# A change to a kernel

A Trainium2 kernel in Tile. Each change is traced through the code before it is run; then its result is given, and at the end why.

## The inputs

From the reference program:

~~~python
D_MODEL = 1024
BATCH = 1
SEQ = 1024
DEPTH = 2
N_A = max(1, DEPTH // 2)
N_B = DEPTH - N_A
D_CONV = D_MODEL
CONV_K = 3
N_HEADS = 16
HEAD_DIM = D_MODEL // N_HEADS
D_ATTN = N_HEADS * HEAD_DIM
Q_BLOCK = 128
EPS = 1e-6
kernel_name = "yoco_shortconv_stickbreaking_adaln"
_drawn_inputs = setup_inputs
def setup_inputs(seed: int = 0) -> dict:
    key = jax.random.key(seed)
    ks = jax.random.split(key, 20)
    D = D_MODEL
    nrm = lambda k, shape, s: jax.random.normal(k, shape, jnp.float32) * s
    return {
        "x": nrm(ks[0], (BATCH, SEQ, D), 1.0),
        "c": nrm(ks[1], (BATCH, D), 1.0),
        "a_mod_w": nrm(ks[2], (N_A, D, 3 * D), 0.02),
        "a_mod_b": nrm(ks[3], (N_A, 3 * D), 0.01),
        "a_norm_g": 1.0 + nrm(ks[4], (N_A, D), 0.02),
        "a_w_in": nrm(ks[5], (N_A, D, 4 * D_CONV), D ** -0.5),
        "a_conv_w": nrm(ks[6], (N_A, CONV_K, D_CONV), CONV_K ** -0.5),
        "a_w_out": nrm(ks[7], (N_A, D_CONV, D), D_CONV ** -0.5),
        "kv_mod_w": nrm(ks[8], (D, 2 * D), 0.02),
        "kv_mod_b": nrm(ks[9], (2 * D,), 0.01),
        "kv_norm_g": 1.0 + nrm(ks[10], (D,), 0.02),
        "w_kv": nrm(ks[11], (D, 2 * D_ATTN), D ** -0.5),
        "b_mod_w": nrm(ks[12], (N_B, D, 3 * D), 0.02),
        "b_mod_b": nrm(ks[13], (N_B, 3 * D), 0.01),
        "b_norm_g": 1.0 + nrm(ks[14], (N_B, D), 0.02),
        "b_w_qz": nrm(ks[15], (N_B, D, 2 * D_ATTN), D ** -0.5),
        "b_w_out": nrm(ks[16], (N_B, D_ATTN, D), D_ATTN ** -0.5),
        "final_norm_g": 1.0 + nrm(ks[17], (D,), 0.02),
    }
def setup_inputs(seed=0):
    import zlib
    import numpy as np
    out = dict(_drawn_inputs(seed))
    spreads = {}
    factors = {'a_mod_b': 3.91,
     'a_norm_g': 3.72,
     'kv_mod_b': 8.0,
     'kv_norm_g': 8.0,
     'b_mod_b': 8.0,
     'b_norm_g': 8.0,
     'final_norm_g': 2.885}
    for name, (base, spread) in spreads.items():
        noise = np.random.default_rng([zlib.crc32(name.encode()), seed]).standard_normal(out[name].shape)
        drawn = base * np.exp(spread * noise) if base else spread * noise
        out[name] = __import__('jax').numpy.asarray(drawn.astype(out[name].dtype))
    for name, factor in factors.items():
        out[name] = (out[name] * factor).astype(out[name].dtype)
    return out
~~~

## The kernel

This version passes the check below.

~~~python
import math
from contextlib import ExitStack
import concourse.bass as bass
import concourse.tile as tile
from concourse import mybir
from concourse._compat import with_exitstack
from concourse.masks import make_identity, make_upper_triangular
F32 = mybir.dt.float32
F32R = mybir.dt.float32r
AF = mybir.ActivationFunctionType
ALU = mybir.AluOpType
AX = mybir.AxisListType.X
P = 128
D = 1024
T = 1024
KT = D // P
HALF = 512
NH = T // HALF
DH = 64
NPAIR = 8
EPS = 1e-6
NSFX = 5
SPILL = NPAIR - 2
EARLY = 4
WARM = (6, 6, 3)
WARM_X = 8
REST = (0, 0, 4, 0, 0, 0, 0, 0)
CHUNKS = ((0, 512), (512, 768), (768, 1024))
C_C, C_AB, C_KVB, C_BB, C_AG, C_KVG, C_BG, C_FG, C_CW = 0, 8, 32, 48, 72, 80, 88, 96, 104
@with_exitstack
def decoder_kernel(ctx, tc, vecs, xT, a_mod, kv_mod, b_mod, w_in, w_out_a, w_kv, w_qz, w_out_b, outT):
    nc = tc.nc
    PSUM = bass.MemoryType.PSUM
    const = ctx.enter_context(tc.tile_pool(name="const", bufs=1))
    wpool = ctx.enter_context(tc.tile_pool(name="wpool", bufs=1))
    xk = ctx.enter_context(tc.tile_pool(name="xk", bufs=16))
    dram = ctx.enter_context(tc.tile_pool(name="dram", bufs=1, space=bass.MemoryType.DRAM))
    psum = ctx.enter_context(tc.tile_pool(name="psum", bufs=1, space=PSUM))
    PS_BUFS = {"mm": 2, "z": 2, "tr": 2, "o": 2}
    seq = [0]
    def ps_tile(tag):
        return psum.tile([P, HALF], F32, name=f"ps_{tag}", tag=tag, bufs=PS_BUFS[tag])
    def ps_any():
        tags = ("mm", "z", "tr")
        seq[0] += 1
        return ps_tile(tags[seq[0] % len(tags)])
    vec = const.tile([P, 128], F32, name="vec")
    nc.sync.dma_start(vec, vecs)
    ident = const.tile([P, P], F32, name="ident")
    make_identity(nc, ident)
    floor = const.tile([P, HALF + P], F32, name="floor")
    nc.gpsimd.memset(floor[:, :HALF], 0.0)
    make_upper_triangular(nc, floor[:, HALF:])
    minus = const.tile([P, 1], F32, name="minus")
    nc.gpsimd.memset(minus, -1.0)
    cs = const.tile([P, 8], F32, name="cs")
    nc.scalar.activation(cs, vec[:, C_C:C_C + 8], AF.Sigmoid)
    nc.vector.tensor_mul(cs, cs, vec[:, C_C:C_C + 8])
    one = const.tile([P, 1], F32, name="one")
    nc.gpsimd.memset(one, 1.0)
    x1_dram = dram.tile([KT, P, T], F32, name="x1_dram")
    og_dram = [dram.tile([NPAIR, P, T], F32, name=f"og_{part}") for part in ("hi", "lo")]
    def raw_tile():
        return wpool.tile([P, KT * P], F32, name="raw", tag="raw", bufs=3)
    def sum_groups(out, src):
        n = src.shape[1] // P
        for c0 in range(0, n, 4):
            w = min(4, n - c0)
            ps = ps_tile("o")
            for i in range(w):
                nc.tensor.transpose(ps[:, i * P:(i + 1) * P], src[:, (c0 + i) * P:(c0 + i + 1) * P], ident)
            nc.vector.tensor_reduce(out[:, c0:c0 + w], ps[:, :w * P].rearrange("p (n k) -> p n k", k=P), AX, ALU.add)
            yield slice(c0, c0 + w)
    def column_sums(out, src):
        for _ in sum_groups(out, src):
            pass
    def column_totals(terms, n):
        ps = ps_tile("o")[:, :n]
        for k, (src, factor) in enumerate(terms):
            for i in range(n):
                nc.tensor.matmul(ps[:, i:i + 1], lhsT=src[:, i * P:(i + 1) * P], rhs=factor,
                                 start=(k == 0 and i == 0), stop=(k == len(terms) - 1 and i == n - 1))
        return ps
    def gemv(w, part, stage=None):
        acc = tmp.tile([P, D], F32, name="gacc", tag="gacc", bufs=1)
        width = D if stage else HALF
        for kt in range(KT):
            for c0 in range(0, D, width):
                raw = stage() if stage else tmp.tile([P, HALF], F32, name="graw", tag="graw", bufs=3)
                nc.sync.dma_start(raw, w[kt * P:(kt + 1) * P, part * D + c0:part * D + c0 + width])
                sl = slice(c0, c0 + width)
                if kt == 0:
                    nc.vector.tensor_scalar(acc[:, sl], raw, cs[:, 0:1], None, op0=ALU.mult)
                else:
                    nc.vector.scalar_tensor_tensor(acc[:, sl], raw, cs[:, kt:kt + 1], acc[:, sl],
                                                   op0=ALU.mult, op1=ALU.add)
        return acc
    def warm(src, n):
        for _ in range(n):
            nc.tensor.matmul(ps_tile("z")[:, :P], lhsT=src[:, :P], rhs=src[:, :P], start=True, stop=True)
    def mod_vec(w, part, bias_col, name, stage=None, gain_col=None):
        acc = gemv(w, part, stage)
        s = const.tile([P, 8], F32, name="gsum", tag="gsum", bufs=2)
        v = const.tile([P, 8], F32, name=name)
        b0 = bias_col + 8 * part
        for c in sum_groups(s, acc):
            nc.vector.tensor_add(v[:, c], s[:, c], vec[:, b0 + c.start:b0 + c.stop])
            if gain_col is not None:
                nc.vector.scalar_tensor_tensor(v[:, c], v[:, c], 1.0, vec[:, gain_col + c.start:gain_col + c.stop],
                                               op0=ALU.add, op1=ALU.mult)
        return v
    def split(hi, lo, full, lo_eng):
        nc.scalar.activation(hi, full, AF.Copy)
        lo_eng.tensor_tensor(lo, full, hi.bitcast(F32), op=ALU.subtract)
    def load_weights(src, gain=None, hi_tag="whi", lo_tag="wlo", pool=None, bufs=2, stage=None, shift=None):
        raw = (stage or raw_tile)()
        nc.sync.dma_start(raw, src)
        hi = (pool or wpool).tile([P, KT * P], F32R, name="whi", tag=hi_tag, bufs=bufs)
        lo = (pool or wpool).tile([P, KT * P], F32R, name="wlo", tag=lo_tag, bufs=bufs)
        terms = raw if gain is None else scaled(raw, gain, shift)
        split(hi, lo, raw, nc.gpsimd)
        return terms, hi, lo
    def scaled(raw, gain, shift):
        terms = shift_terms(raw, shift)
        raw3 = raw.rearrange("p (k n) -> p k n", k=KT)
        nc.vector.tensor_tensor(raw3, raw3, gain.unsqueeze(2).broadcast_to([P, KT, P]), op=ALU.mult)
        return terms
    def shift_terms(raw, shift):
        acc = const.tile([P, P], F32, name="bacc", tag="bacc", bufs=3)
        nc.vector.tensor_scalar(acc, raw[:, 0:P], shift[:, 0:1], None, op0=ALU.mult)
        for kt in range(1, KT):
            nc.vector.scalar_tensor_tensor(
                acc, raw[:, kt * P:(kt + 1) * P], shift[:, kt:kt + 1], acc, op0=ALU.mult, op1=ALU.add)
        return acc
    def shift_bias(acc, tag):
        bias = const.tile([P, 1], F32, name="bias", tag="bias", bufs=8)
        ps = ps_tile(tag)
        nc.tensor.transpose(ps[:, :P], acc, ident)
        nc.vector.tensor_reduce(bias, ps[:, :P], AX, ALU.add)
        return bias
    def linear(ps, w, ah, al, sl, kts=range(KT)):
        hi, lo = w
        for kt in kts:
            wh, wl = hi[:, kt * P:(kt + 1) * P], lo[:, kt * P:(kt + 1) * P]
            nc.tensor.matmul(ps, lhsT=wh, rhs=ah[kt][:, sl], start=(kt == kts[0]), stop=False)
            nc.tensor.matmul(ps, lhsT=wh, rhs=al[kt][:, sl], start=False, stop=False)
            nc.tensor.matmul(ps, lhsT=wl, rhs=ah[kt][:, sl], start=False, stop=(kt == kts[-1]))
    def rms_columns(ssq, lo_t=0, hi_t=T, more=None, total=None):
        n = (hi_t - lo_t) // P
        v = const.tile([P, 8], F32, name="rv", tag="rv", bufs=2)[:, :n]
        y = const.tile([P, 8], F32, name="ry", tag="ry", bufs=2)[:, :n]
        t = const.tile([P, 8], F32, name="rt", tag="rt", bufs=2)[:, :n]
        if total is not None:
            pass
        elif more is None:
            column_sums(v, ssq[:, lo_t:hi_t])
            total = v
        else:
            total = column_totals([(ssq[:, lo_t:hi_t], one), (more, one)], n)
        nc.vector.tensor_scalar(v, total, 1.0 / D, EPS, op0=ALU.mult, op1=ALU.add)
        I32 = mybir.dt.int32
        nc.vector.tensor_scalar(t.bitcast(I32), v.bitcast(I32), 1, None, op0=ALU.arith_shift_right)
        nc.vector.tensor_scalar(y.bitcast(I32), t.bitcast(I32), -1.0, float(0x5F3759DF), op0=ALU.mult, op1=ALU.add)
        for _ in range(3):
            nc.vector.tensor_mul(t, y, y)
            nc.vector.scalar_tensor_tensor(t, t, -0.5, v, op0=ALU.mult, op1=ALU.mult)
            nc.vector.scalar_tensor_tensor(y, t, 1.5, y, op0=ALU.add, op1=ALU.mult)
        return y
    def row_block(y, c0, w):
        pb = ps_tile("o")
        for i in range(w):
            nc.tensor.transpose(pb[:, i * P:(i + 1) * P], y[:, c0 + i:c0 + i + 1].broadcast_to([P, P]), ident)
        return pb[:, :w * P]
    def rms_rows(y, rbc, lo_t=0, hi_t=T):
        n = (hi_t - lo_t) // P
        for c0 in range(0, n, 4):
            w = min(4, n - c0)
            nc.vector.tensor_copy(rbc[:, lo_t + c0 * P:lo_t + (c0 + w) * P], row_block(y, c0, w))
    def rms_scale(ssq, rbc, lo_t=0, hi_t=T):
        rms_rows(rms_columns(ssq, lo_t, hi_t), rbc, lo_t, hi_t)
    def halves():
        return [slice(h * HALF, (h + 1) * HALF) for h in range(NH)]
    papw = ExitStack()
    yk = papw.enter_context(tc.tile_pool(name="yk", bufs=16))
    tmp = papw.enter_context(tc.tile_pool(name="tmpa", bufs=1))
    def stile():
        return tmp.tile([P, HALF], F32, name="s", tag="s", bufs=10)
    rbc_a = const.tile([P, T], F32, name="rbc", tag="rbc", bufs=1)
    def ytile():
        return xk.tile([P, T], F32, name="stage", tag="xk")
    M_B, M_C, M_U, M_Z = 0, 1, 2, 3
    def gain_half(c, out):
        acc = tmp.tile([P, HALF], F32, name="hacc", tag="graw", bufs=3)
        cols = slice(D + c * HALF, D + (c + 1) * HALF)
        for kt in range(0, KT, 2):
            raw = ytile()
            nc.sync.dma_start(raw.rearrange("p (k n) -> p k n", k=2),
                              a_mod[kt * P:(kt + 2) * P, cols].rearrange("(k p) n -> p k n", p=P))
            for k, sl in enumerate(halves()):
                if kt + k == 0:
                    nc.vector.tensor_scalar(acc, raw[:, sl], cs[:, 0:1], None, op0=ALU.mult)
                else:
                    nc.vector.scalar_tensor_tensor(acc, raw[:, sl], cs[:, kt + k:kt + k + 1], acc,
                                                   op0=ALU.mult, op1=ALU.add)
            if c == 0 and kt // 2 < len(WARM):
                warm(raw, WARM[kt // 2])
            if kt + 2 < KT:
                yield
        column_sums(out, acc)
        b0 = C_AB + KT + 4 * c
        nc.vector.tensor_add(out, out, vec[:, b0:b0 + 4])
        nc.vector.scalar_tensor_tensor(out, out, 1.0, vec[:, C_AG + 4 * c:C_AG + 4 * c + 4], op0=ALU.add, op1=ALU.mult)
        yield
    gain_a = [const.tile([P, 4], F32, name=f"gain_a{c}") for c in range(2)]
    for _ in gain_half(0, gain_a[0]):
        pass
    rest = gain_half(1, gain_a[1])
    first = {M_C: load_weights(w_in[M_C * KT], stage=ytile)}
    xh, xl = [], []
    ssq = ps_tile("o")[:, :KT]
    for kt in range(KT):
        xr = ytile()
        nc.sync.dma_start(xr, xT[kt * P:(kt + 1) * P, :])
        if kt == 0:
            warm(xr, WARM_X)
        h = yk.tile([P, T], F32R, name="xh", tag="yk")
        l = yk.tile([P, T], F32R, name="xl", tag="yk")
        for sl in halves() if kt < 2 else (slice(0, T),):
            g = gain_a[kt // 4][:, kt % 4:kt % 4 + 1]
            nc.scalar.activation(h[:, sl], xr[:, sl], AF.Copy, scale=g)
            nc.vector.scalar_tensor_tensor(l[:, sl], xr[:, sl], g, h[:, sl].bitcast(F32), op0=ALU.mult, op1=ALU.subtract)
        xh.append(h)
        xl.append(l)
        if kt == 0:
            first[M_U] = load_weights(w_in[M_U * KT], stage=ytile)
        nc.scalar.activation(xr, xr, AF.Square)
        with tc.high_priority():
            for i in range(KT):
                nc.tensor.matmul(ssq[:, i:i + 1], lhsT=xr[:, i * P:(i + 1) * P], rhs=one,
                                 start=(kt == 0 and i == 0), stop=(kt == KT - 1 and i == KT - 1))
        if kt == 3:
            raw_b = ytile()
            nc.sync.dma_start(raw_b, w_in[M_B * KT])
        for _ in range(REST[kt]):
            next(rest)
        if kt == 3:
            hi_b, lo_b = (tmp.tile([P, 2 + T], F32R, name="wb", tag="v", bufs=2)[:, :T] for _ in range(2))
            split(hi_b, lo_b, raw_b, nc.gpsimd)
            first[M_B] = raw_b, hi_b, lo_b
    def lin(w):
        out = []
        for sl in halves():
            ps = ps_any()
            linear(ps, w, xh, xl, sl)
            out.append(ps)
        return out
    for m in (M_C, M_U):
        pss = lin(first[m][1:])
        first[m] = first[m][0], [stile() for _ in pss]
        for s, ps in zip(first[m][1], pss):
            nc.scalar.activation(s, ps, AF.Copy)
    with tc.high_priority():
        y_a = rms_columns(None, total=ssq)
        shift_a = mod_vec(a_mod, 0, C_AB, "shift_a", ytile)
        rms_rows(y_a, rbc_a)
    first[M_B] = first[M_B][0], lin(first[M_B][1:])
    def modulated(x, gain, rms, shift, hi, lo):
        nc.vector.scalar_tensor_tensor(x, x, gain, rms, op0=ALU.mult, op1=ALU.mult)
        nc.scalar.activation(hi, x, AF.Identity, bias=shift)
        nc.vector.scalar_tensor_tensor(lo, x, shift, hi.bitcast(F32), op0=ALU.add, op1=ALU.subtract)
    nh = [xk.tile([P, T], F32R, name="nh", tag="xk") for _ in range(KT)]
    nl = [xk.tile([P, T], F32R, name="nl", tag="xk") for _ in range(KT)]
    with tc.high_priority():
        for sl in halves():
            for kt in range(KT):
                x = stile()
                nc.sync.dma_start(x, xT[kt * P:(kt + 1) * P, sl])
                modulated(x, gain_a[kt // 4][:, kt % 4:kt % 4 + 1], rbc_a[:, sl], shift_a[:, kt:kt + 1],
                          nh[kt][:, sl], nl[kt][:, sl])
    PARTS = [("gate_a", a_mod, 2, C_AB, None), ("shift_kv", kv_mod, 0, C_KVB, None),
             ("gain_kv", kv_mod, 1, C_KVB, C_KVG), ("shift_b", b_mod, 0, C_BB, None),
             ("gain_b", b_mod, 1, C_BB, C_BG), ("gate_b", b_mod, 2, C_BB, None)]
    mods = {}
    def late(m):
        if m in first:
            raw, pss = first[m]
        else:
            w = load_weights(w_in[m * KT])
            raw, pss = w[0], lin(w[1:])
        out = []
        bias = shift_bias(shift_terms(raw, shift_a), "o")
        for sl, ps in zip(halves(), pss):
            s = ps if m in (M_C, M_U) else stile()
            nc.vector.tensor_mul(s, ps, rbc_a[:, sl])
            nc.scalar.activation(s, s, AF.Identity, bias=bias)
            out.append(s)
        return out
    def proj(m, j):
        if j == 0:
            return late(m)
        w = load_weights(w_in[m * KT + j])[1:]
        out = []
        for sl in halves():
            ps = ps_any()
            linear(ps, w, nh, nl, sl)
            out.append(ps)
        return out
    yh, yl = [], []
    for j in range(KT):
        def cw(i):
            c0 = C_CW + i * KT + j
            return vec[:, c0:c0 + 1]
        v = tmp.tile([P, 2 + T], F32, name="v", tag="v", bufs=2)
        nc.vector.memset(v[:, 0:2], 0.0)
        yh_j = yk.tile([P, T], F32R, name="yh", tag="yk")
        yl_j = yk.tile([P, T], F32R, name="yl", tag="yk")
        sc = proj(M_C, j)
        if j > 0:
            for h, ps in enumerate(sc):
                sc[h] = stile()
                nc.scalar.activation(sc[h], ps, AF.Copy)
        su = proj(M_U, j)
        if j == 0:
            ready = proj(M_B, 0), proj(M_Z, 0)
        cvs = []
        for h in range(NH):
            o = h * HALF
            nc.vector.tensor_mul(v[:, 2 + o:2 + o + HALF], su[h], sc[h])
            cv = stile()
            nc.scalar.activation(cv, v[:, 2 + o:2 + o + HALF], AF.Copy, scale=cw(2))
            nc.vector.scalar_tensor_tensor(cv, v[:, 1 + o:1 + o + HALF], cw(1), cv, op0=ALU.mult, op1=ALU.add)
            nc.vector.scalar_tensor_tensor(cv, v[:, o:o + HALF], cw(0), cv, op0=ALU.mult, op1=ALU.add)
            cvs.append(cv)
        sb = ready[0] if j == 0 else proj(M_B, j)
        for h in range(NH):
            nc.vector.tensor_mul(cvs[h], sb[h], cvs[h])
        sz = ready[1] if j == 0 else proj(M_Z, j)
        for h, sl in enumerate(halves()):
            sg = stile()
            nc.scalar.activation(sg, sz[h], AF.Sigmoid)
            nc.vector.tensor_mul(sg, sz[h], sg)
            nc.gpsimd.tensor_tensor(sg, sg, cvs[h], op=ALU.mult)
            split(yh_j[:, sl], yl_j[:, sl], sg, nc.gpsimd)
        yh.append(yh_j)
        yl.append(yl_j)
        if 2 <= j < 2 + len(PARTS):
            name, w, part, bcol, gcol = PARTS[j - 2]
            mods[name] = mod_vec(w, part, bcol, name, gain_col=gcol)
    rbc_b = const.tile([P, T], F32, name="rbc", tag="rbc", bufs=1)
    x1h = [xk.tile([P, T], F32R, name="x1h", tag="xk") for _ in range(KT)]
    x1l = [xk.tile([P, T], F32R, name="x1l", tag="xk") for _ in range(KT)]
    for sl in halves():
        ssq1 = tmp.tile([P, HALF], F32, name="ssq1", tag="graw", bufs=3)
        xs = []
        for j in range(KT):
            w = load_weights(w_out_a[j])[1:]
            xr = stile()
            xs.append(xr)
            nc.sync.dma_start(xr, xT[j * P:(j + 1) * P, sl])
            ps = ps_any()
            linear(ps, w, yh, yl, sl)
            nc.vector.scalar_tensor_tensor(xr, ps, mods["gate_a"][:, j:j + 1], xr, op0=ALU.mult, op1=ALU.add)
            nc.sync.dma_start(x1_dram[j, :, sl], xr)
            if j == 0:
                nc.scalar.activation(ssq1, xr, AF.Square)
            else:
                sq = tmp.tile([P, HALF], F32, name="sq1", tag="graw", bufs=3)
                nc.scalar.activation(sq, xr, AF.Square)
                nc.vector.tensor_add(ssq1, ssq1, sq)
        rms_scale(ssq1, rbc_b[:, sl], 0, HALF)
        for kt, x in enumerate(xs):
            nc.vector.tensor_mul(x, x, rbc_b[:, sl])
            split(x1h[kt][:, sl], x1l[kt][:, sl], x, nc.vector if sl.start and kt % 2 else nc.gpsimd)
        if sl.start == 0:
            def first_raw(raw, w, m):
                nc.sync.dma_start(raw, w)
                return raw, scaled(raw, mods["gain_" + m], mods["shift_" + m])
            firsts = [
                first_raw(tmp.tile([P, D], F32, name="raw1", tag="gacc", bufs=1), w_kv[0], "kv"),
                first_raw(tmp.tile([P, 2 + T], F32, name="raw1", tag="v", bufs=2)[:, :T], w_qz[0], "b"),
                first_raw(raw_tile(), w_kv[NPAIR], "kv")]
    def parts(raw, pool=wpool, tags=("whi", "wlo"), bufs=2):
        hi, lo = (pool.tile([P, KT * P], F32R, name=n, tag=t, bufs=bufs) for n, t in zip(("whi", "wlo"), tags))
        split(hi, lo, raw, nc.gpsimd)
        return hi, lo
    first_w = [parts(raw) for raw, _ in firsts[:2]]
    papw.close()
    att = ctx.enter_context(tc.tile_pool(name="att", bufs=1, reuse_waits="tile"))
    sfx = [att.tile([P, T + 1], F32, name=f"sfx{i}") for i in range(NSFX)]
    for t in sfx:
        nc.vector.memset(t[:, T:], 1.0)
    nrow = [0]
    vt = att.tile([P, 1 + HALF], F32, name="vt")
    def next_sfx():
        nrow[0] += 1
        return sfx[nrow[0] % NSFX]
    def prepared(src, gain, shift):
        terms, hi, lo = load_weights(src, gain, shift=shift)
        return with_bias((hi, lo), terms)
    def with_bias(w, terms):
        bias = []
        def late():
            if not bias:
                bias.append(shift_bias(terms, "mm"))
            return bias[0]
        return w, late
    def projected(w, sl, ps_get=lambda: ps_tile("mm")):
        ps = ps_get()
        linear(ps, w, x1h, x1l, sl)
        return ps
    def half(a):
        return slice(a * DH, (a + 1) * DH)
    def project_qkv(p):
        def qk_tile(name):
            return att.tile([P, T], F32R, name=name, tag="qk", bufs=10)
        def move(dst, src):
            nc.sync.dma_start(dst.bitcast(F32), src.bitcast(F32))
        def evacuate(src, bias, hi, lo):
            bias = bias()
            nc.scalar.activation(hi, src, AF.Identity, bias=bias)
            nc.vector.scalar_tensor_tensor(lo, src, bias, hi.bitcast(F32), op0=ALU.add, op1=ALU.subtract)
        A, B = half(0), half(1)
        kl = [qk_tile("kl") for _ in range(2)]
        kh = [qk_tile("kh") for _ in range(2)]
        def keys(sl, t, bias):
            evacuate(t, bias, kh[0][:, sl], kl[0][:, sl])
            for k in (kh, kl):
                move(k[1][A, sl], k[0][B, sl])
                move(k[1][B, sl], k[0][B, sl])
                move(k[0][B, sl], k[0][A, sl])
        qq = [qk_tile("qq") for _ in range(2)]
        def queries(sl, t, bias):
            ql = att.tile([P, HALF], F32, name="ql", tag="pt", bufs=2).bitcast(F32R)
            evacuate(t, bias, qq[0][:, sl], ql)
            move(qq[1][B, sl], qq[0][B, sl])
            move(qq[1][A, sl], ql[B])
            move(qq[0][B, sl], ql[A])
        vv = []
        def values(sl, src, bias):
            if sl.start == 0:
                nc.gpsimd.memset(vt[:, :1], 0.0)
            else:
                nc.gpsimd.tensor_copy(vt[:, :1], vt[:, HALF:])
            nc.scalar.activation(vt[:, 1:], src, AF.Identity, bias=bias())
            t = att.tile([P, HALF], F32, name="dv", tag="pt", bufs=2)
            nc.gpsimd.tensor_tensor(t, vt[:, :HALF], vt[:, 1:], op=ALU.subtract)
            ps = ps_tile("tr")
            for i in range(4):
                nc.tensor.transpose(ps[:, i * P:(i + 1) * P], t[:, i * P:(i + 1) * P], ident)
            v = att.tile([P, 4, 4, DH], F32R, name="vv", tag="vv", bufs=4)
            src = ps.rearrange("p (b a d) -> p b a d", b=4, a=2)
            nc.scalar.activation(v[:, :, 0::3, :], src, AF.Copy)
            nc.vector.tensor_tensor(v[:, :, 1:3, :], src, v[:, :, 0::3, :].bitcast(F32), op=ALU.subtract)
            vv.append(v)
        if p == 0:
            first_w.append(parts(firsts[2][0], att, ("vv", "vv"), 4))
            (kw, kb), (qw, qb), (vw, vb) = (with_bias(w, terms) for w, (_, terms) in zip(first_w, firsts))
            for sl in halves():
                keys(sl, projected(kw, sl, ps_any), kb)
                queries(sl, projected(qw, sl, ps_any), qb)
                values(sl, projected(vw, sl, ps_any), vb)
        else:
            kw, kb = prepared(w_kv[p], mods["gain_kv"], mods["shift_kv"])
            for sl in halves():
                keys(sl, projected(kw, sl), kb)
            qw, qb = prepared(w_qz[p], mods["gain_b"], mods["shift_b"])
            for sl in halves():
                queries(sl, projected(qw, sl), qb)
            vw, vb = prepared(w_kv[NPAIR + p], mods["gain_kv"], mods["shift_kv"])
            for sl in halves():
                values(sl, projected(vw, sl), vb)
        return [(kh[a], kl[a], qq[a]) for a in range(2)], vv
    SC = 1.0 / math.sqrt(DH)
    def attention(p, heads, vv):
        o = att.tile([P, T], F32, name="o", tag="o", bufs=2)
        for a in range(2):
            kh, kl, qq = heads[a]
            own, oth = half(a), half(1 - a)
            for g in range(4):
                if g % 2 == 0:
                    ops = ps_tile("o")
                ocol = (g % 2) * 2 * P
                first = True
                sf = [next_sfx() for _ in range(2)]
                for c in reversed(range(g // 2 + 1)):
                    c0 = c * HALF
                    rows = []
                    for r in range(2):
                        i = 2 * g + r
                        n = (i + 1) * P
                        w = min(HALF, n - c0)
                        qs = slice(i * P, (i + 1) * P)
                        zps = ps_tile("z")
                        nc.tensor.matmul(zps[:, :w], lhsT=qq[:, qs], rhs=kh[:, c0:c0 + w], start=True, stop=False)
                        nc.tensor.matmul(zps[:, :w], lhsT=qq[:, qs], rhs=kl[:, c0:c0 + w], start=False, stop=True)
                        s0 = T - n + c0
                        om = sf[r][:, s0:s0 + w]
                        nc.scalar.activation(om, zps[:, :w], AF.Sigmoid, scale=-SC)
                        rev = om[:, ::-1]
                        z0 = HALF + P - w if s0 + w == T else 0
                        nc.vector.tensor_tensor_scan(rev, rev, floor[:, z0:z0 + w][:, ::-1], sf[r][:, s0 + w:s0 + w + 1],
                                                     op0=ALU.mult, op1=ALU.max)
                        rows.append(om)
                    for jp in reversed(range(2 * c, min(2 * c + 2, g + 1))):
                        last = jp == g
                        w = 384 if last else 512
                        tp = ps_tile("tr")
                        blocks = [(2 * jp, 0), (2 * jp, 1)] + ([(2 * jp + 1, 1)] if last else [(2 * jp + 1, 0), (2 * jp + 1, 1)])
                        for s, (jb, r) in enumerate(blocks):
                            nc.tensor.transpose(tp[:, s * P:(s + 1) * P], rows[r][:, jb * P - c0:(jb + 1) * P - c0], ident)
                        ah = att.tile([P, HALF], F32R, name="ah", tag="ah", bufs=2)
                        al = att.tile([P, HALF], F32R, name="al", tag="al", bufs=2)
                        nc.scalar.activation(ah[:, :w], tp[:, :w], AF.Identity, bias=minus)
                        nc.vector.scalar_tensor_tensor(al[:, :w], tp[:, :w], -1.0, ah[:, :w].bitcast(F32),
                                                       op0=ALU.add, op1=ALU.subtract)
                        for jj in range(2):
                            jb = 2 * jp + jj
                            vs = vv[jb // 4][:, jb % 4, 2 * a:2 * a + 2, :].rearrange("p a d -> p (a d)")
                            if last and jj == 1:
                                rs, cols = slice(2 * P, 3 * P), slice(ocol + P, ocol + 2 * P)
                            else:
                                rs, cols = slice(jj * 2 * P, (jj + 1) * 2 * P), slice(ocol, ocol + 2 * P)
                            end = jp == 0 and jj == 1
                            nc.tensor.matmul(ops[:, cols], lhsT=vs, rhs=ah[:, rs], start=first, stop=False)
                            nc.tensor.matmul(ops[:, cols], lhsT=vs, rhs=al[:, rs], start=False, stop=end)
                            first = False
                if g % 2 == 1:
                    sl = slice((g // 2) * HALF, (g // 2 + 1) * HALF)
                    nc.scalar.activation(o[own, sl], ops[oth, :], AF.Copy)
                    nc.vector.tensor_add(o[own, sl], ops[own, :], o[own, sl])
        return o
    def silu_z(p):
        w, bias = prepared(w_qz[NPAIR + p], mods["gain_b"], mods["shift_b"])
        out = []
        for sl in halves():
            ps = projected(w, sl)
            t = att.tile([P, HALF], F32, name="sgb", tag="sz", bufs=3)
            nc.scalar.activation(t, ps, AF.Sigmoid, bias=bias())
            nc.vector.scalar_tensor_tensor(t, ps, bias(), t, op0=ALU.add, op1=ALU.mult)
            out.append((sl, t))
        return out
    def gate(p, o, pts):
        for sl, t in pts:
            nc.gpsimd.tensor_tensor(o[:, sl], o[:, sl], t, op=ALU.mult)
    cur = project_qkv(0)
    for p in range(NPAIR):
        o = attention(p, *cur)
        if p + 1 < NPAIR:
            sz = silu_z(p)
            gate(p, o, sz)
            if p < SPILL:
                for sl, t in sz:
                    nc.scalar.activation(t.bitcast(F32R), o[:, sl], AF.Copy)
                    nc.gpsimd.tensor_tensor(o[:, sl].bitcast(F32R), o[:, sl], t, op=ALU.subtract)
                    nc.sync.dma_start(og_dram[0][p, :, sl], t)
                    nc.sync.dma_start(og_dram[1][p, :, sl], o[:, sl])
            else:
                o_before = o
            cur = project_qkv(p + 1)
    sz = silu_z(NPAIR - 1)
    def og_split(full):
        h = xk.tile([P, T], F32R, name="oh", tag="xk")
        l = xk.tile([P, T], F32R, name="ol", tag="xk")
        split(h, l, full, nc.vector)
        oh.append(h)
        ol.append(l)
    def residual(j):
        x2 = att.tile([P, T], F32, name="x2", tag="qk", bufs=10)
        nc.sync.dma_start(x2, x1_dram[j])
        return x2
    def add_out(x2, j, sl, w, kts):
        ps = ps_any()[:, :sl.stop - sl.start]
        linear(ps, w, oh, ol, sl, kts)
        nc.vector.scalar_tensor_tensor(x2[:, sl], ps, mods["gate_b"][:, j:j + 1], x2[:, sl], op0=ALU.mult, op1=ALU.add)
    oh, ol = [], []
    ws = [load_weights(w_out_b[0])[1:]]
    for p in range(SPILL):
        for parts, src, name in ((oh, og_dram[0], "oh"), (ol, og_dram[1], "ol")):
            t = xk.tile([P, T], F32R, name=name, tag="xk")
            nc.sync.dma_start(t.bitcast(F32), src[p])
            parts.append(t)
    x2 = []
    for j in range(EARLY):
        if j > 0:
            ws.append(load_weights(w_out_b[j])[1:])
        x2.append(residual(j))
        for sl in halves():
            add_out(x2[j], j, sl, ws[j], range(SPILL))
    og_split(o_before)
    gate(NPAIR - 1, o, sz)
    og_split(o)
    last_w = {kt: load_weights(w_out_b[:, :, kt * P:(kt + 1) * P].rearrange("j p n -> p j n"))[1:]
              for kt in range(SPILL, KT)}
    ssq2 = att.tile([P, T], F32, name="ssq2", tag="o", bufs=2)
    rbc_c = const.tile([P, T], F32, name="rbc", tag="rbc", bufs=1)
    def squares(j, sl, keep=False):
        sq = None
        if j == 0:
            nc.scalar.activation(ssq2[:, sl], x2[j][:, sl], AF.Square)
        else:
            sq = att.tile([P, HALF], F32, name="sq2", tag="sz", bufs=3)[:, :sl.stop - sl.start]
            nc.scalar.activation(sq, x2[j][:, sl], AF.Square)
            if not keep:
                nc.vector.tensor_add(ssq2[:, sl], ssq2[:, sl], sq)
        nc.scalar.activation(x2[j][:, sl], x2[j][:, sl], AF.Copy, scale=vec[:, C_FG + j:C_FG + j + 1])
        return sq
    for j in range(EARLY):
        for sl in halves():
            ps = ps_any()
            k = slice(j * P, (j + 1) * P)
            for kt in range(SPILL, KT):
                hi, lo = last_w[kt]
                nc.tensor.matmul(ps, lhsT=hi[:, k], rhs=oh[kt][:, sl], start=(kt == SPILL), stop=False)
                nc.tensor.matmul(ps, lhsT=hi[:, k], rhs=ol[kt][:, sl], start=False, stop=False)
                nc.tensor.matmul(ps, lhsT=lo[:, k], rhs=oh[kt][:, sl], start=False, stop=(kt == KT - 1))
            nc.vector.scalar_tensor_tensor(x2[j][:, sl], ps, mods["gate_b"][:, j:j + 1], x2[j][:, sl],
                                           op0=ALU.mult, op1=ALU.add)
            squares(j, sl)
    def finish(sl):
        rms_scale(ssq2, rbc_c, sl.start, sl.stop)
        for j in range(KT):
            eng = nc.vector if j % 3 == 2 else nc.gpsimd
            eng.tensor_tensor(x2[j][:, sl], x2[j][:, sl], rbc_c[:, sl], op=ALU.mult)
            nc.sync.dma_start(outT[j * P:(j + 1) * P, sl], x2[j][:, sl])
    def finish_last(sl, sq):
        w = sl.stop - sl.start
        scale = row_block(rms_columns(ssq2, sl.start, sl.stop, sq), 0, w // P)
        for j in range(0, KT, 2):
            out = att.tile([P, 2, w], F32, name="out", tag=("ah", "al")[j // 2 % 2], bufs=2)
            for i in range(2):
                nc.vector.tensor_tensor(out[:, i], x2[j + i][:, sl], scale, op=ALU.mult)
            nc.sync.dma_start(outT[j * P:(j + 2) * P, sl].rearrange("(j p) t -> p j t", p=P), out)
    ws = {}
    for c, (a, b) in enumerate(CHUNKS):
        sl = slice(a, b)
        for j in range(EARLY, KT):
            if c == 0:
                ws[j] = load_weights(w_out_b[j], None, "vv", "vv", att, 4)[1:] if j >= KT - 2 else load_weights(w_out_b[j])[1:]
                x2.append(residual(j))
            add_out(x2[j], j, sl, ws[j], range(KT))
            sq = squares(j, sl, c == len(CHUNKS) - 1 and j == KT - 1)
        if c < len(CHUNKS) - 1:
            finish(sl)
        else:
            finish_last(sl, sq)
def kernel(**inputs):
    import numpy as np
    import concourse.bacc as bacc
    from concourse.bass_utils import run_bass_kernel_spmd
    g = {k: np.asarray(v) for k, v in inputs.items()}
    def cols(v):
        return v.reshape(-1, P).T
    def tiles(w):
        n = w.shape[1]
        return np.ascontiguousarray(w.reshape(KT, P, n // P, P).transpose(2, 1, 0, 3)).reshape(n // P, P, KT * P)
    vecs = np.concatenate([
        cols(g["c"]), cols(g["a_mod_b"]), cols(g["kv_mod_b"]), cols(g["b_mod_b"]), cols(g["a_norm_g"]),
        cols(g["kv_norm_g"]), cols(g["b_norm_g"]), cols(g["final_norm_g"]), cols(g["a_conv_w"]),
    ], axis=1)
    arrays = {
        "vecs": np.ascontiguousarray(vecs),
        "xT": np.ascontiguousarray(g["x"][0].T),
        "a_mod": np.ascontiguousarray(g["a_mod_w"][0]),
        "kv_mod": np.ascontiguousarray(g["kv_mod_w"]),
        "b_mod": np.ascontiguousarray(g["b_mod_w"][0]),
        "w_in": tiles(g["a_w_in"][0]),
        "w_out_a": tiles(g["a_w_out"][0]),
        "w_kv": tiles(g["w_kv"]),
        "w_qz": tiles(g["b_w_qz"][0]),
        "w_out_b": tiles(g["b_w_out"][0]),
    }
    nc = bacc.Bacc("TRN2", target_bir_lowering=False, num_devices=1)
    args = [nc.dram_tensor(k, a.shape, mybir.dt.from_np(a.dtype), kind="ExternalInput").ap()
            for k, a in arrays.items()]
    out = nc.dram_tensor("outT", (D, T), F32, kind="ExternalOutput").ap()
    with tile.TileContext(nc, schedule_with_timeline_sim=True) as tc:
        decoder_kernel(tc, *args, out)
    r = run_bass_kernel_spmd(nc, [arrays], core_ids=[0])
    return np.ascontiguousarray(r.results[0]["outT"].T)[None]
~~~

## The check

Each version is built for the chip and then run in the instruction-level simulator with its race detector on. The run must end, and the outputs must be finite and agree with the reference within bounds. A version can fail by a data race, a semaphore race, a deadlock, NaN or inf, wrong values, a read of memory that it has not written, or a refusal by the build. The simulator fills memory that was never written with NaN and refuses most reads of bytes that still belong to an earlier tile. Tile gives a tile its slot at its first write; tiles of one tag take their slots in the order in which the code first writes them, while other ready work may be reordered; a deadlock over slots is found when the kernel is built.

## Change 1, to the kernel above

~~~diff
--- before.py
+++ after.py
@@ -38,6 +38,7 @@
     psum = ctx.enter_context(tc.tile_pool(name="psum", bufs=1, space=PSUM))
     PS_BUFS = {"mm": 2, "z": 2, "tr": 2, "o": 2}
     seq = [0]
+    last = {}
     def ps_tile(tag):
         return psum.tile([P, HALF], F32, name=f"ps_{tag}", tag=tag, bufs=PS_BUFS[tag])
     def ps_any():
@@ -169,7 +170,7 @@
     def row_block(y, c0, w):
         pb = ps_tile("o")
         for i in range(w):
-            nc.tensor.transpose(pb[:, i * P:(i + 1) * P], y[:, c0 + i:c0 + i + 1].broadcast_to([P, P]), ident)
+            last["pe"] = nc.tensor.transpose(pb[:, i * P:(i + 1) * P], y[:, c0 + i:c0 + i + 1].broadcast_to([P, P]), ident)
         return pb[:, :w * P]
     def rms_rows(y, rbc, lo_t=0, hi_t=T):
         n = (hi_t - lo_t) // P
@@ -263,20 +264,24 @@
         y_a = rms_columns(None, total=ssq)
         shift_a = mod_vec(a_mod, 0, C_AB, "shift_a", ytile)
         rms_rows(y_a, rbc_a)
+    spread = last["pe"]
     first[M_B] = first[M_B][0], lin(first[M_B][1:])
     def modulated(x, gain, rms, shift, hi, lo):
         nc.vector.scalar_tensor_tensor(x, x, gain, rms, op0=ALU.mult, op1=ALU.mult)
         nc.scalar.activation(hi, x, AF.Identity, bias=shift)
-        nc.vector.scalar_tensor_tensor(lo, x, shift, hi.bitcast(F32), op0=ALU.add, op1=ALU.subtract)
+        last["row"] = nc.vector.scalar_tensor_tensor(lo, x, shift, hi.bitcast(F32), op0=ALU.add, op1=ALU.subtract)
     nh = [xk.tile([P, T], F32R, name="nh", tag="xk") for _ in range(KT)]
     nl = [xk.tile([P, T], F32R, name="nl", tag="xk") for _ in range(KT)]
     with tc.high_priority():
         for sl in halves():
             for kt in range(KT):
                 x = stile()
-                nc.sync.dma_start(x, xT[kt * P:(kt + 1) * P, sl])
+                last["load"] = nc.sync.dma_start(x, xT[kt * P:(kt + 1) * P, sl])
                 modulated(x, gain_a[kt // 4][:, kt % 4:kt % 4 + 1], rbc_a[:, sl], shift_a[:, kt:kt + 1],
                           nh[kt][:, sl], nl[kt][:, sl])
+            if sl.start == 0:
+                first_rows = last["row"]
+    last_rows, last_load = last["row"], last["load"]
     PARTS = [("gate_a", a_mod, 2, C_AB, None), ("shift_kv", kv_mod, 0, C_KVB, None),
              ("gain_kv", kv_mod, 1, C_KVB, C_KVG), ("shift_b", b_mod, 0, C_BB, None),
              ("gain_b", b_mod, 1, C_BB, C_BG), ("gate_b", b_mod, 2, C_BB, None)]
@@ -286,12 +291,19 @@
             raw, pss = first[m]
         else:
             w = load_weights(w_in[m * KT])
-            raw, pss = w[0], lin(w[1:])
+            with tc.issue_after(spread.ins):
+                raw, pss = w[0], lin(w[1:])
         out = []
-        bias = shift_bias(shift_terms(raw, shift_a), "o")
+        bias = const.tile([P, 1], F32, name="bias", tag="bias", bufs=8)
+        pb = ps_tile("o")[:, :1]
+        for kt in range(KT):
+            nc.tensor.matmul(pb, lhsT=raw[:, kt * P:(kt + 1) * P], rhs=shift_a[:, kt:kt + 1],
+                             start=(kt == 0), stop=(kt == KT - 1))
+        nc.vector.tensor_copy(bias, pb)
         for sl, ps in zip(halves(), pss):
             s = ps if m in (M_C, M_U) else stile()
-            nc.vector.tensor_mul(s, ps, rbc_a[:, sl])
+            with tc.issue_after(first_rows.ins):
+                nc.vector.tensor_mul(s, ps, rbc_a[:, sl])
             nc.scalar.activation(s, s, AF.Identity, bias=bias)
             out.append(s)
         return out
@@ -345,7 +357,8 @@
         yl.append(yl_j)
         if 2 <= j < 2 + len(PARTS):
             name, w, part, bcol, gcol = PARTS[j - 2]
-            mods[name] = mod_vec(w, part, bcol, name, gain_col=gcol)
+            with tc.issue_after(last_load.ins), tc.issue_after(last_rows.ins):
+                mods[name] = mod_vec(w, part, bcol, name, gain_col=gcol)
     rbc_b = const.tile([P, T], F32, name="rbc", tag="rbc", bufs=1)
     x1h = [xk.tile([P, T], F32R, name="x1h", tag="xk") for _ in range(KT)]
     x1l = [xk.tile([P, T], F32R, name="x1l", tag="xk") for _ in range(KT)]
~~~

### Trace

**1. The diff, hunk by hunk.**
- `last = {}` is a Python dict and touches no memory.
- `row_block` keeps the handle of its last transpose as `last["pe"]`.
- `spread` is that handle after `rms_rows(y_a, rbc_a)`. `modulated` and the x loads record handles too, giving `first_rows` (vector, half 0, kt=7), `last_rows` (vector, half 1, kt=7) and `last_load` (sync).
- `late`: the matmuls of `lin` are queued behind `spread` when m is not in `first`. The bias becomes eight fp32 matmuls into `pb`, tag "o", [128,1], plus a vector copy. Each `tensor_mul` is queued behind `first_rows`.
- The `mod_vec` calls at j=2..7 are queued behind `last_load` and `last_rows`.

**2. Names.** `last["pe"]` is set in `row_block`, whose first call is in `rms_rows(y_a, rbc_a)`, just before `spread = last["pe"]`. With n=8 that makes two blocks of four transposes, so `spread` is the eighth. In `attention`, `last = jp == g` binds a name local to that function; it neither reads nor damages the outer dict. `row_block` is called later from `finish_last` and only overwrites the entry. `first_rows` is bound when `sl.start == 0`, the first trip, before `late` runs. `pb` in `late` is local. Each edge starts at an instruction traced after its target, so the edges alone form no cycle.

**3. Value of the new bias.** The old path: `shift_terms` gave acc[p,n] = Σ_kt raw[p, kt·128+n]·shift[p,kt]; the transpose and reduction summed over p. The new path: `lhsT=raw[:, kt*P:(kt+1)*P]` [128,128] with `rhs=shift_a[:, kt:kt+1]` [128,1] gives Σ_p raw[p, kt·128+n]·shift[p,kt] at output partition n. Accumulating kt=0..7 gives the same sum on the same partition. Both operands are F32, as in `column_totals`, so no reduced-precision format enters. `raw` is unscaled for these loads, because `scaled` is called on none of them; `split` only reads it.

**4. PSUM flags and bank.** `start` is set at kt=0 and `stop` at kt=7. The Trainium skill's PSUM page says the first matmul of a group must clear the has_written bits over its bank, and that a second such group open in that bank would break the sum. `ps_tile("o")` is [128,512] F32, 2 KiB, a whole bank, so only this group lives there. The output is column 0 over all 128 partitions, and the copy reads exactly that column. Vector may read PSUM, and `bias` is in SBUF. The first writer of `bias` is now `tensor_copy`; the later `activation(... bias=bias)` reads it under the same name. Tag "bias" has 8 buffers and these are its first four tiles.

**5. Is the writer of `shift_a` complete?** `mod_vec` writes columns 0:4 then 4:8. The bias matmuls read all eight singly, and tile tracking supplies the data dependencies.

**6. Tag "xk": can `first_rows` wait on something that waits on `first_rows`?** There are 16 slots. Three raws (C, U, B) live there and are last read in `late`, whose code follows the nh/nl writes. Once the other stage tiles go, 13 slots serve nh0, nl0, ..., nl5, nh6. nl6, nh7 and nl7 wait for the three raws. `first_rows` writes nl7, so it needs all three freed.

The new edge holds each `tensor_mul` in `late` until `first_rows`. Does freeing raw B or raw U need one of those products? The readers of raw B are `split` and the eight bias matmuls; those need `shift_a` and an "o" bank. The "o" tiles of C, U and B come in that order with two buffers: C and U take both, and B needs C's `tensor_copy`. That copy stands outside `issue_after(first_rows.ins)`, and needs only `pb` and a free bias slot. So C's copy, U's copy and B's matmuls proceed without any product. The raws free, nl7 gets its slot, `first_rows` runs, and the products follow. No cycle closes.

**7. Tag "s", 10 slots.** C and U hold four until j=0's `v` product. The 16 x tiles share six. x0 to x5 take them; x6 waits for x0's lo. In half 0 each x ends with its own lo, which needs only xk slots. In half 1 nh and nl already exist, so x8..x15 rotate. B's two and Z's two s tiles are first written after the sixteen x tiles in code order, so their products already sit after the tail of the x chain. The `first_rows` edge adds a wait on something earlier than that. C and U multiply in place, in slots already held.

**8. PSUM tags around the held products.** The `ps_any` counter gives C z,tr; U mm,z; B tr,mm; Z z,tr. C and U are evacuated by ScalarE copies with no new edge. B then holds one tr and one mm; Z one z and one tr, so tr is full at two and the others have a spare. The delayed readers are the products, and by step 6 `first_rows` needs neither mm, z nor tr. j=1's C takes mm and z, both free.

**9. Z behind `spread`.** `spread` needs `y_a` (from `ssq`), and two "o" banks. None needs Z's PSUM or weights. `load_weights` is outside the block, and its whi/wlo slots come back after the C projection, as U holds the second. xh and xl in "yk" stay until Z's matmuls finish; yh_j is first written later. The "v" pair of hi_b and lo_b is freed by B's projection, which is not held. Nothing in `spread`'s chain waits on these.

**10. `mod_vec` behind two handles.** For j=2..7, its sync loads follow `last_load` and its vector work follows `last_rows`. Those finish nh and nl, which j=1's projections already need. The "graw" and "gacc" tiles take slots at their first writes, now later; the x chain uses "s" and "xk" only. The transposes in `sum_groups` are on the PE, so these edges do not touch them; they wait for data from `gacc`.

**11. Data ordering.** The added edges carry no semaphore, and nothing leans on them for data: `tensor_mul` reads ps and `rbc_a` through tracked tiles, as do the matmuls. The removed vector reads of raw become PE reads, and they are accessors of the same tile, so the slot is released only after them.

**12. Weighing.** The riskiest access is the PE reading raw in `late` while nl7 waits for that slot with the products held behind `first_rows`. It is closed by `nc.vector.tensor_copy(bias, pb)` standing outside the held block. The rest is bookkeeping or ordering along program order. The printed lines do not show the builder's handling of `.ins`, but this use matches its stated purpose. A pass is expected.

Verdict before the run: it passes the check (chance of passing: 88 in 100).

### Result

The version passed the check. It also gave the right result on a Trainium2 chip.

## Why change 1 passed

A near version deadlocked:

~~~text
DeadlockException: Deadlock detected!
Tile graw_1340 (needed by I-1341, InstDMACopy from kernel.py::91) is waiting for a slot of tag 'graw' (without tag= or offset=, a tile's tag is its name) of pool 'tmpa' (bufs=3); all of that tag's slots are held by graw_1331, graw_1334, graw_1337.
Tile nl_580 (needed by I-616, InstTensorScalarPtr from kernel.py::272) is waiting for a slot of tag 'xk' of pool 'xk' (bufs=16); all of that tag's slots are held by nh_566, nh_567, nh_568, nh_569, nh_570, nh_571, nh_572, nl_574, nl_575, nl_576, nl_577, nl_578, nl_579, stage_156, stage_187, stage_274.
[cut]
~~~

From that version to this one:

~~~diff
--- before.py
+++ after.py
@@ -277,10 +277,10 @@
             for kt in range(KT):
                 x = stile()
-                nc.sync.dma_start(x, xT[kt * P:(kt + 1) * P, sl])
+                last["load"] = nc.sync.dma_start(x, xT[kt * P:(kt + 1) * P, sl])
                 modulated(x, gain_a[kt // 4][:, kt % 4:kt % 4 + 1], rbc_a[:, sl], shift_a[:, kt:kt + 1],
                           nh[kt][:, sl], nl[kt][:, sl])
             if sl.start == 0:
                 first_rows = last["row"]
-    last_rows = last["row"]
+    last_rows, last_load = last["row"], last["load"]
     PARTS = [("gate_a", a_mod, 2, C_AB, None), ("shift_kv", kv_mod, 0, C_KVB, None),
              ("gain_kv", kv_mod, 1, C_KVB, C_KVG), ("shift_b", b_mod, 0, C_BB, None),
@@ -295,6 +295,10 @@
                 raw, pss = w[0], lin(w[1:])
         out = []
-        with tc.issue_after(last_rows.ins):
-            bias = shift_bias(shift_terms(raw, shift_a), "o")
+        bias = const.tile([P, 1], F32, name="bias", tag="bias", bufs=8)
+        pb = ps_tile("o")[:, :1]
+        for kt in range(KT):
+            nc.tensor.matmul(pb, lhsT=raw[:, kt * P:(kt + 1) * P], rhs=shift_a[:, kt:kt + 1],
+                             start=(kt == 0), stop=(kt == KT - 1))
+        nc.vector.tensor_copy(bias, pb)
         for sl, ps in zip(halves(), pss):
             s = ps if m in (M_C, M_U) else stile()
@@ -354,5 +358,5 @@
         if 2 <= j < 2 + len(PARTS):
             name, w, part, bcol, gcol = PARTS[j - 2]
-            with tc.issue_after(last_rows.ins):
+            with tc.issue_after(last_load.ins), tc.issue_after(last_rows.ins):
                 mods[name] = mod_vec(w, part, bcol, name, gain_col=gcol)
     rbc_b = const.tile([P, T], F32, name="rbc", tag="rbc", bufs=1)
~~~

The rule is in the code plus the message: a slot of tag 'xk' comes back only when every reader of its tile has run, so no such reader may be queued behind work that needs that slot.

The nh and nl tiles need 16 slots of 'xk', but the raws of C, U and B still hold three. The message shows it: seven nh, six nl and three stage tiles fill all 16, and nl_580 waits.

In the near version the vector reads in `shift_terms(raw, shift_a)` stood under `issue_after(last_rows.ins)`. `last_rows` itself needs every nl tile, so the circle closes. Here the raws are read by the bias matmuls and `split`; those matmuls and `nc.vector.tensor_copy(bias, pb)` stand outside any edge, so the three slots free.

The message also shows graw_1340 waiting, with three graw tiles held. Their vector readers were behind `last_rows` while the loads were not; likely such a load could also stand on the sync queue ahead of an x load. `issue_after(last_load.ins)` now puts the loads after the x loads. Whether either change alone would be enough: not run.

The trace in hindsight. The forecast was right. Step 6 decided it: its 13 slots, nh0 to nh6 and nl0 to nl5, beside three raws, match the seven nh, six nl and three stage tiles in the message, and nl_580 is the nl6 that step 6 lists first as waiting. The `ps_any` order in step 8 recounts correctly.

Step 10 is thin. It notes that the loads follow `last_load`, but does not say what a graw load placed ahead of the x loads could block. The result settles the slot doubts of steps 6 to 10, the bias value of step 3 and the bank group of step 4; the chip run agrees.

To carry over. When an ordering edge is added to a reader of a pooled tile, check whether the edge's target, or anything before it, needs that tile's slot. For loads whose consumers are held back, check also which later loads share their queue.
